# A change to a kernel

A Trainium2 kernel in raw Bass. Each change is traced through the code before it is run; then its result is given, and at the end why.

## The inputs

From the reference program:

~~~python
D_MODEL = 2048
BATCH = 1
SEQ = 256
DEPTH = 1
HEAD_DIM = 128
SB_HEADS = 8
DSA_HEADS = 8
IDX_HEADS = 16
IDX_DIM = 64
TOPK_MAX = 256
D_FF = 5632
CONV_WIDTH = 3
Q_BLOCK = 128
ROPE_THETA = 10000.0
NORM_EPS = 1e-6
N_MOD = 6
SB_WIDTH = SB_HEADS * HEAD_DIM
DSA_WIDTH = DSA_HEADS * HEAD_DIM
IDX_Q_WIDTH = IDX_HEADS * IDX_DIM
IN_SPLIT_SIZES = (SB_WIDTH, SB_WIDTH, SB_WIDTH, DSA_WIDTH, DSA_WIDTH, DSA_WIDTH,
                  IDX_Q_WIDTH, IDX_DIM, IDX_HEADS, D_MODEL, D_MODEL)
IN_WIDTH = 3 * SB_WIDTH + 3 * DSA_WIDTH + IDX_Q_WIDTH + IDX_DIM + IDX_HEADS + 2 * D_MODEL
N_META = 16
CONV_W = D_MODEL // 2
N_CONV_GROUPS = 16
CONV_K = 3
RWKV_W = D_MODEL // 2
HEAD_N = 64
N_RWKV_HEADS = RWKV_W // HEAD_N
DECAY_LORA = 96
AAA_LORA = 96
GATE_LORA = 256
FFN_K = 3
RMS_EPS = 1e-6
GN_EPS = 64e-5
DECAY_SCALE = math.exp(-0.5)
CONV_COLS = 3 * CONV_W
RWKV_COLS = 3 * RWKV_W + DECAY_LORA + AAA_LORA + GATE_LORA
IN_COLS = CONV_COLS + RWKV_COLS
def setup_inputs(seed=0):
    out = dict(first_inputs(seed))
    for name, value in second_inputs(seed + 1).items():
        if name != "x":
            out[name + "_2"] = value
    return out
def setup_inputs(seed=0):
    import zlib
    import numpy as np
    out = dict(_drawn_inputs(seed))
    spreads = {}
    factors = {'conv_b': 4.674,
     'w_decay_up_2': 8.0,
     'a_up_2': 3.4,
     'k_k_2': 8.0,
     'ln_x_w_2': 2.995,
     'ln_x_b_2': 7.735}
    for name, (base, spread) in spreads.items():
        noise = np.random.default_rng([zlib.crc32(name.encode()), seed]).standard_normal(out[name].shape)
        drawn = base * np.exp(spread * noise) if base else spread * noise
        out[name] = jnp.asarray(drawn.astype(out[name].dtype))
    for name, factor in factors.items():
        out[name] = (out[name] * factor).astype(out[name].dtype)
    return out
~~~

## The kernel

This version passes the check below. Parts that the changes do not touch are left out, as marked.

~~~python
import math
from contextlib import ExitStack
import numpy as np
import concourse.bass as bass
from concourse import mybir
F32 = mybir.dt.float32
F32R = mybir.dt.float32r
I32 = mybir.dt.int32
ACT = mybir.ActivationFunctionType
ALU = mybir.AluOpType
AX = mybir.AxisListType.X
P = 128
D = 2048
WORK = 18432
KD = D // P
T = 256
META = 16
NT = META + T
F = 5632
KF = F // P
HD = 128
IDX_HEADS = 16
IDX_D = 64
TOPK = 64
UNIT = 256
KH = KD // 2
SLOT = KH * UNIT
NSLOT = 4
# ... lines 29 to 54 left out
KW = W // P
# ... lines 56 to 62 left out
RW_OFF = 3 * W
LORA_OFF = RW_OFF + 3 * W
# ... lines 65 to 71 stand in the diff
LEVELS = [2, 4, 8, 16, 32]
META_LEVELS = 3
CONSTS = [("ident", P), ("tri", P), ("heads", P), ("past", 384), ("seen", 384), ("invf", 2), ("sign", 2), ("pick", 30),
          ("causal", P), ("first", C), ("first_turned", C), ("halves", C)] + [(f"level{b}", C) for b in LEVELS]
ADA_SLOTS = 4
STREAM = [("ga", 1, 16, 4, 1), ("sb", 4, 6, 3, 1), ("ki", 1, 2, 2, 3), ("qi", 1, 8, 4, 1), ("dsa", 4, 6, 3, 1),
# ... lines 78 to 80 left out
PLAN = {p[0]: p for p in STREAM}
AFTER = {a[0]: b[0] for a, b in zip(STREAM, STREAM[1:])}
UP_I = PLAN["up"][1]
# ... lines 84 to 86 left out
    if phase in CROSSED and first(i) and u < 4:
# ... lines 88 to 90 left out
    return 2 if phase in CROSSED and first(i) and s == 0 else 2 * s + 1
def offsets(table):
    at, where = 0, {}
# ... lines 94 to 98 left out
    count, before = [0] * NSLOT, {}
    for name, iters, units, slots, dmas in STREAM:
        before[name] = list(count)
# ... lines 102 to 105 left out
    count, before = 0, {}
    for name, iters, units, _, _ in STREAM:
        before[name] = count
# ... lines 109 to 112 left out
def first(i):
    return isinstance(i, int) and i == 0
class Steps:
    def __init__(self, eng, sem):
        self.eng, self.sem, self.base, self.i, self.per, self.n = eng, sem, 0, 0, 0, 0
    def begin(self, i, per=None):
# ... lines 119 to 131 left out
        self.base, self.i, self.per, self.n = self.base + count * self.per, 0, 0, 0
    def mark(self, ins):
        self.n += 1
        ins.then_inc(self.sem, 1)
    def wait(self):
        self.eng.wait_ge(self.sem, self.base + self.i * self.per + self.n)
# ... lines 138 to 140 left out
def repeat(eng, count, body):
    body(0)
    if count > 1:
        with eng.Fori(1, count) as i:
            body(i)
# ... lines 146 to 152 left out
def build(nc, A, out):
    before, unit0 = landed_before(), units_before()
    with ExitStack() as ctx:
        cursor = [SBUF_START]
        def sb(name, shape, dt=F32, at=None):
            where = cursor[0] if at is None else at
            t = nc.alloc_sbuf_tensor_at(name, shape, dt, offset=where, align_bytes=32)
            if at is None:
                cursor[0] += -(-4 * int(np.prod(shape[1:])) // 32) * 32
            return t
        def sem(name):
            return ctx.enter_context(nc.semaphore(name))
        bank = ctx.enter_context(nc.psum_tensor("bank", [P, 8, 512], F32))
        ring = sb("ring", [P, NSLOT, SLOT])
        whi_at = cursor[0]
        whi = sb("whi", [P, 2, SLOT], F32R)
        wlo = sb("wlo", [P, 2, SLOT], F32R)
        res = sb("res", [P, KD, NT])
        hx_at = cursor[0]
# ... lines 172 to 178 stand in the diff
        cw, cwidth = offsets(CONSTS)
        params = sb("params", [P, pwidth])
        consts = sb("consts", [P, cwidth])
# ... lines 182 to 187 stand in the diff
        sq = sb("sq", [P, KD, NT], at=hx_at + 4 * KD * NT)
        rms = sb("rms", [P, NT], at=xs_at + 4 * 4 * NT)
# ... lines 190 to 192 left out
        epsc = sb("epsc", [P, 2])
# ... lines 194 to 207 left out
        def param(name, a=None, b=None):
            lo, hi = pw[name]
            return params[:, lo:hi] if a is None else params[:, lo + a:lo + (a + 1 if b is None else b)]
        def pcol(name, i):
            lo, _ = pw[name]
            return params[:, bass.ds(i + lo, 1)] if not isinstance(i, int) else params[:, lo + i:lo + i + 1]
        def const(name):
            lo, hi = cw[name]
            return consts[:, lo:hi]
# ... lines 217 to 233 left out
        def weights(slot, k, n):
            return ring[:, slot, 0:k * n].rearrange("p (k n) -> p k n", k=k)
# ... lines 236 to 242 stand in the diff
        tile_done = sem("tile_done")
        h_scaled, h_hi, h_lo, h_meta = sem("h_scaled"), sem("h_hi"), sem("h_lo"), sem("h_meta")
# ... lines 245 to 253 left out
        act_step, dve_step = sem("act_step"), sem("dve_step")
        ones_set = sem("ones_set")
        stored = sem("stored")
        squared, summed, rooted = (sem(n) for n in ("squared", "summed", "rooted"))
# ... lines 258 to 269 left out
        c_landed, c_ready = sem("c_landed"), sem("c_ready")
        b_copied, x_read = sem("b_copied"), sem("x_read")
# ... lines 272 to 277 stand in the diff
            sem(n) for n in ("cum_done", "exps_done", "feat_done", "zeroed", "nb_done", "nb_ready", "kb_done", "kb_ready",
                             "nt_done", "tt_set", "g_set"))
# ... lines 280 to 288 left out
        evac = {n: sem(f"{n}_evac") for n in ("ki", "qi", "up", "rkv", "lora", "conv2", "mix2", "up2")}
        def arrived(eng, phase, u, i):
            _, _, units, slots, dmas = PLAN[phase]
            n = 16 * dmas
            eng.wait_ge(landed[u % slots], before[phase][u % slots] + n * (u // slots + 1) + i * (n * (units // slots)))
        def multiplied(eng, phase, u, i):
            eng.wait_ge(used, twice(phase, u, i) + 2)
        def twice(phase, u, i):
            return i * (2 * PLAN[phase][2]) + 2 * (unit0[phase] + u)
        def half_of(t, u, h, n):
            return t[:, u % 2, h * SLOT // 2:(h * SLOT + n) // 2]
        def round_half(phase, u, i, h, n=SLOT):
            if h == 0:
                arrived(nc.scalar, phase, u, i)
            if unit0[phase] or u >= 2 or not isinstance(i, int) or i:
                nc.scalar.wait_ge(used, twice(phase, u, i) + (h - 3))
            nc.scalar.activation(half_of(whi, u, h, n), ring[:, u % PLAN[phase][3], h * n // 2:(h + 1) * n // 2], ACT.Copy)\
                .then_inc(hi_done, 1)
        def round_unit(phase, u, i, n=SLOT):
            for h in range(2):
                round_half(phase, u, i, h, n)
        def rest_half(phase, u, i, h, n=SLOT):
            nc.vector.wait_ge(hi_done, twice(phase, u, i) + (h + 1))
            nc.vector.tensor_tensor(half_of(wlo, u, h, n), ring[:, u % PLAN[phase][3], h * n // 2:(h + 1) * n // 2],
                                    half_of(whi, u, h, n).bitcast(F32), ALU.subtract).then_inc(lo_done, 1)
        def rest_unit(phase, u, i, n=SLOT):
            for h in range(2):
                rest_half(phase, u, i, h, n)
        def is_split(pe, phase, u, h, i):
            pe.wait_ge(lo_done, twice(phase, u, i) + (h + 1))
        KI_N = KH * 144
        def first_half_read(eng, phase):
            eng.wait_ge(used, twice(phase, PLAN[phase][2] - 1, PLAN[phase][1] - 1) + 1)
        def all_read(eng, phase):
            multiplied(eng, phase, PLAN[phase][2] - 1, PLAN[phase][1] - 1)
# ... lines 324 to 335 left out
        def x_number(phase, u, i):
            return i * PLAN[phase][2] + (xunit0[phase] + u)
# ... lines 338 to 356 left out
        def threefold(out_ap, a, b, start, stop):
            kw = dict(skip_group_check=True)
            nc.tensor.matmul(out_ap, a[0], b[0], start=start, stop=False, **kw)
            nc.tensor.matmul(out_ap, a[0], b[1], start=False, stop=False, **kw)
            return nc.tensor.matmul(out_ap, a[1], b[0], start=False, stop=stop, **kw)
# ... lines 362 to 450 left out
        def pick_heads(j):
            return const("pick")[:, 14 - 2 * j:14 - 2 * j + RH]
# ... lines 453 to 459 stand in the diff
            eng.drain().then_inc(phase_done, stands_for)
            if meet:
                eng.wait_ge(phase_done, 3 * n)
        @block.sync
        def _(sp):
            def ada_row(u):
                f = u % 2 * KD + u // 2
                return feature_major(A["w_ada_turned"])[:, f:f + 1, :]
            sp.dma_start(c_all, A["c_rows"]).then_inc(c_landed, 16)
            def load_ada(u):
                if u >= ADA_SLOTS:
                    sp.wait_ge(ada_used, u - ADA_SLOTS + 1)
# ... lines 472 to 480 stand in the diff
                    sp.wait_ge(lo_done, twice("ga", k - NSLOT, 0) + 2)
                sp.dma_start(weights(k % NSLOT, 1, D), feature_major(A["w_in"])[:, k:k + 1, GATE_OFF:GATE_OFF + D])\
# ... lines 483 to 486 left out
                if k == 4:
                    sp.dma_start(consts[:], A["consts"]).then_inc(consts_in, 16)
            sp.wait_ge(ada_used, 2 * KD)
            sp.dma_start(posi, A["pos"]).then_inc(consts_in, 16)
            free = [(lo_done, twice("ga", KD - NSLOT + s, 0) + 2) for s in range(NSLOT)]
            def phase(name, units):
                _, count, per, slots, _ = PLAN[name]
                def read(u, i):
                    return lo_done, twice(name, u, i) + 2
                def body(i):
                    for u in range(per):
                        if first(i) and u < slots:
                            if free[u] is not None:
                                sp.wait_ge(*free[u])
                        else:
                            sp.wait_ge(*read(u - slots, i))
                        for dst, src in units(u, i):
                            sp.dma_start(dst, src).then_inc(landed[u % slots], 16)
# ... lines 505 to 553 left out
            sp.wait_ge(*free[3])
            sp.dma_start(ring[0:LORA, 3, 0:W], A["w_decay_up_2"]).then_inc(lora_landed, 16)
            sp.dma_start(ring[0:LORA, 3, W:2 * W], A["a_up_2"]).then_inc(lora_landed, 16)
            phase("conv2", halves_of("conv2", w2, lambda s: s * W, UNIT))
            sp.wait_ge(loraup_tiles, 2 * KW)
            sp.dma_start(weights(3, 2, W), feature_major(A["g_up_2"])).then_inc(lora_landed, 16)
            free[3] = (gate_tiles, KW)
            free[0] = free[1] = (tok_done, 4)
            def mix_units(u, i):
                v = feature_major(A["w_out_2"])[:, 2 * u:2 * u + 2, :]
                return [(weights(u % NSLOT, 2, W), v[:, :, i * W:(i + 1) * W])]
# ... lines 565 to 577 stand in the diff
                    ready(k)
                squares_made["act"] += 1
                nc.scalar.activation(sq[:, k, 0:n], src(k), ACT.Square).then_inc(squared, 1)
        def load_root_table():
            n = norms["act"]
            nc.scalar.activation(root_table[:, n:n + 1], epsc[:, 0:1], ACT.Sqrt)
        def norm_root(act, n):
            norms["act"] += 1
            act.wait_ge(summed, norms["act"])
            nc.scalar.activation(rms[:, 0:n], bank[:, 0, 0:n], ACT.Sqrt, scale=1.0 / D, bias=epsc[:, 0:1]).then_inc(rooted, 1)
        def norm_pe(pe, n, free=None, free_squares=1, added=False):
            if free:
                pe.wait_ge(*free)
            made = squares_made["pe"]
            squares_made["pe"] += KD
            ks = [0] + list(range(KD // 2, KD)) if added else list(range(KD))
            for k in ks:
                pe.wait_ge(squared, made + max(KD // 2 + 1 if added else free_squares, k + 1))
                last = nc.tensor.matmul(bank[:, 0, 0:n], ones[:], sq[:, k, 0:n], start=k == 0, stop=k == KD - 1)
            last.then_inc(summed, 1)
        def norm_inverse(dve, n, step):
            norms["dve"] += 1
            dve.wait_ge(rooted, norms["dve"])
            step(nc.vector.reciprocal(rms[:, 0:n], rms[:, 0:n]))
# ... lines 602 to 621 left out
        x1 = res[:, :, META:NT]
# ... lines 623 to 625 left out
        def _(pe):
# ... lines 627 to 696 left out
            def sb(i):
                if not first(i):
                    pe.wait_ge(q_read, i)
                project("sb", 0, i, False, 0)
                if not first(i):
                    sb_scores(i)
                project("sb", 1, i, False, 1)
                if not first(i):
                    sb_sums(i)
                    pe.wait_ge(v_read, i)
                project("sb", 2, i, True, 2)
                if not first(i):
                    sb_values(i)
# ... lines 710 to 860 left out
            def pair_of_tiles(phase, s, i, rhs, width, free, wide=False, between=None):
                for quarter in range(4):
                    quarter_of_pair(phase, s, 2 * s + quarter // 2, quarter, i, rhs, width, free, wide)
                    if between:
                        between(quarter)
# ... lines 866 to 875 left out
            def linear(phase, src, free=None, sums=None):
                _, count, per, _, _ = PLAN[phase]
                def body(i):
                    def bank_free(q):
                        if not first(i):
                            if free:
                                free(i, q)
                            else:
                                pe.wait_ge(evac[phase], i * per + (q + 1 - per))
                    if first(i):
                        for u in range(4):
                            s, half = pair_of(phase, u, i)
                            for quarter in (2 * half, 2 * half + 1):
                                quarter_of_pair(phase, s, u, quarter, i, *src(s)[0:2], bank_free, src(s)[2])
# ... lines 890 to 896 stand in the diff
                def body(i):
                    for u in range(per):
                        pe.wait_ge(x_lo, x_number(phase, u, i) + 1)
                        b = [xs[:, u % 2, n, 0:T] for n in range(2)]
                        for h in range(2):
                            is_split(pe, phase, u, h, i)
                            for m in range(h * KW, (h + 1) * KW):
                                if first(i) and u == 0 and m % 2 == 0:
                                    bank_free(m // 2)
                                last = threefold(bank[:, m // 2, (m % 2) * T:(m % 2 + 1) * T],
                                                 [x[:, u % 2, m * P:(m + 1) * P] for x in (whi, wlo)], b,
                                                 first(i) and u == 0 and m % 2 == 0, False)
                            last.then_inc(used, 1)
                repeat(pe, count, body)
# ... lines 911 to 917 left out
            norm_pe(pe, T, free=(tile_done, TOLD["wo"] + 2))
# ... lines 919 to 1283 left out
            linear("up2", lambda s: (hx[:, :, :, META - HALO:NT], T + HALO, False) if s % 2 == 0 else
                   (hx[:, :, :, META:NT], T, True), sums=2)
            phase_end(pe, 21, meet=False)
            def pair_read(b):
                if b // 2 % 2 == 0:
# ... lines 1289 to 1297 stand in the diff
            step = Steps(act, act_step)
# ... lines 1299 to 1307 stand in the diff
            act.wait_ge(rms_ready, 1)
            def modulation(k):
                act.wait_ge(ada_used, 2 * k + 2)
                nc.scalar.activation(mod[:, 0, k:k + 1], mod[:, 0, k:k + 1], ACT.Identity, bias=param("b_ada", k))
                step(nc.scalar.activation(gain[:, 0, k:k + 1], mod[:, 1, k:k + 1], ACT.Identity, scale=param("g_mix", k),
                                          bias=mod[:, 2, k:k + 1]))
# ... lines 1314 to 1476 left out
            def by_rows_act(phase, src, made):
                _, count, per, _, _ = PLAN[phase]
                def body(i, last):
                    if first(i):
                        act.wait_ge(*made)
                    for u in range(2, per):
                        round_x(phase, u, i, src(u, i))
                        round_unit(phase, u, i)
                    for u in range(2):
                        if not last:
                            round_x(phase, u, i + 1, src(u, i + 1))
                            round_unit(phase, u, i + 1)
                    if last and phase in AFTER:
                        round_unit(AFTER[phase], 0, 0)
                        round_half(AFTER[phase], 1, 0, 0)
                rotated(act, count, body)
            by_rows_act("wo", lambda u, i: [tile(mergedT, i * 4 + u)], (merged, KD))
            load_root_table()
            square_tiles(T, range(KD), lambda k: x1[:, k, :], lambda k: act.wait_ge(tile_done, TOLD["wo"] + k + 1))
# ... lines 1496 to 1500 left out
            def linear_act(phase, read, roots=None, then=None):
                _, count, per, _, _ = PLAN[phase]
                def body(i, last):
                    crossed = phase in CROSSED and first(i)
                    if crossed:
# ... lines 1506 to 1509 left out
                        round_unit(phase, 5, i)
# ... lines 1511 to 1517 stand in the diff
                            if last and then:
                                if then == "down":
# ... lines 1520 to 1525 left out
            def up(s, i):
# ... lines 1527 to 1529 left out
                for t in range(2):
                    q = 2 * s + t
                    nc.scalar.activation(cv[:, q, 0:T], bank[:, q, T:2 * T], ACT.Copy).then_inc(rest_copied, 1)
                for t in range(2):
                    q = 2 * s + t
                    f = 4 * i + (2 * (s // 2) + t + (KF if s % 2 else 0))
                    act.wait_ge(joined, i * 8 + (q + 1))
                    nc.scalar.activation(cv[:, q, 0:T], us[:, q, :], ACT.Identity, scale=pcol("conv_w", 4 * KF + f),
                                         bias=pcol("conv_b", f)).then_inc(tap_done, 1)
                if s % 2:
# ... lines 1540 to 1546 stand in the diff
            nc.scalar.activation(hhi[:, :, 0:META], hT[:, :, 0:META], ACT.Copy).then_inc(h_meta, 1)
            by_rows_act("down", lambda u, i: [tile(actT, i * 4 + u)], (acted, KF))
            phase_end(act, 10, meet=False)
            def hand_raw(ready, src, dst, g, then=None):
                for f in range(KD):
                    act.wait_ge(tile_done, ready + f + 1)
                    nc.scalar.activation(dst(hhi, f), src(f), ACT.Copy, scale=g[:, f:f + 1]).then_inc(h_hi, 1)
                    nc.scalar.activation(dst(tok_squares, f), src(f), ACT.Square).then_inc(tok_squared, 1)
# ... lines 1555 to 1591 left out
            def beside_conv2(k):
# ... lines 1593 to 1601 left out
                if 7 <= k < 7 + 2 * KW:
# ... lines 1603 to 1605 left out
                    nc.scalar.activation((lw, aa)[u][:, j, :], bank[:, 6 + (n + 1) % 2, 0:NT], ACT.Sigmoid,
                                         bias=param(("w0", "a0")[u], j)).then_inc(loraup_evac, 1)
# ... lines 1608 to 1717 left out
                def src(u):
                    return [yconv[:, k, MIX_AT:NT] if k < KW else zr[:, k - KW, MIX_AT:NT] for k in (2 * u, 2 * u + 1)]
# ... lines 1720 to 1747 left out
            def up2(s, i):
                if s == 0 and not first(i):
                    act.wait_ge(evac["up2"], i * 8)
                if s % 2 == 0:
                    for t in range(2):
                        act.wait_ge(gate_scaled, i * 4 + (s + t + 1))
                        nc.scalar.activation(cv[:, 2 * s + t, 0:T], cv[:, 2 * s + t + 2, HALO:T + HALO], ACT.Copy,
                                             scale=pcol("conv_ffn", 4 * i + (s + t + 2 * KF))).then_inc(tap_done, 1)
                else:
                    multiplied(act, "up2", last_unit("up2", s, i), i)
                    for t in range(2):
                        nc.scalar.activation(us[:, 2 * s + t, :], bank[:, 2 * s + t, T:2 * T], ACT.Copy).then_inc(rest_copied, 1)
                    for t in range(2):
                        act.wait_ge(evac["up2"], i * 8 + (2 * s - 2 + t + 1))
                        nc.scalar.activation(sa[:, s - 1 + t, :], cv[:, 2 * s - 2 + t, 0:T], ACT.Silu).then_inc(silu_done, 1)
            linear_act("up2", up2, roots=2, then="down2")
            phase_end(act, 21, meet=False)
# ... lines 1765 to 1773 stand in the diff
            step = Steps(dve, dve_step)
            nc.vector.memset(epsc[:, 0:1], EPS)
            nc.vector.memset(epsc[:, 1:2], GN_EPS)
# ... lines 1777 to 1799 left out
            def ada_sum(u):
                dve.wait_ge(ada_landed[u % ADA_SLOTS], 16 * (u // ADA_SLOTS + 1))
                row = ada_tile(u)
                nc.vector.scalar_tensor_tensor(row, row, 1.0, c_all, ALU.mult, ALU.mult,
                                               accum_out=mod[:, u % 2, u // 2:u // 2 + 1]).then_inc(ada_used, 1)
            def scale_tile(k):
                nc.vector.tensor_tensor(hT[:, k, 0:T], x1[:, k, :], rms[:, 0:T], ALU.mult).then_inc(h_scaled, 1)
            ada_sum(0)
            ada_sum(1)
# ... lines 1809 to 1815 stand in the diff
                rest_unit("ga", k, 0)
                if k == 0:
# ... lines 1818 to 1829 stand in the diff
            rest_unit("sb", 1, 0)
# ... lines 1831 to 1836 left out
            def late_sum(before, j, c, cs, at, ring_=late_ring):
                n = j % NSLOT
                dve.wait_ge(late_landed[n], before * (16 // NSLOT) + 16 * (j // NSLOT + 1))
                to = late_sums[:, c, at:at + 1] if isinstance(at, int) else late_sums[:, c, bass.ds(at, 1)]
                nc.vector.scalar_tensor_tensor(ring_[:, n, :], ring_[:, n, :], 1.0, cs, ALU.mult, ALU.mult,
                                               accum_out=to).then_inc(late_used, 1)
# ... lines 1843 to 2080 left out
            def by_rows_dve(phase, src, beside=None):
                _, count, per, _, _ = PLAN[phase]
                def body(i, last):
                    for u in range(2, per):
                        rest_x(phase, u, i, src(u, i))
                        rest_unit(phase, u, i)
                        if beside:
                            beside(i, *((3 * u - 6, 3 * u - 3) if last else (2 * u - 4, 2 * u - 2)))
                    for u in range(2):
                        if not last:
                            rest_x(phase, u, i + 1, src(u, i + 1))
                            rest_unit(phase, u, i + 1)
                            if beside:
                                beside(i, 2 * u + 4, 2 * u + 6)
                    if last and phase in AFTER:
                        rest_unit(AFTER[phase], 0, 0)
                    if last and beside:
                        beside(i, 6, 8)
# ... lines 2099 to 2107 left out
            by_rows_dve("wo", lambda u, i: [tile(mergedT, i * 4 + u)], beside=late_wo)
# ... lines 2109 to 2124 left out
            def linear_dve(phase, read, inverses=None, then=None, beside=None):
                _, count, per, _, _ = PLAN[phase]
                def body(i, last):
                    step.begin(i)
                    crossed = phase in CROSSED and first(i)
                    if crossed:
# ... lines 2131 to 2135 left out
                        for s in range(2):
                            read(s, i)
# ... lines 2138 to 2144 stand in the diff
                            if last and then:
                                for u in range(2):
# ... lines 2147 to 2181 left out
            def late_beside(s, i, last):
# ... lines 2183 to 2187 left out
                per, row0 = {0: ((0, 0, 4, 4), 0), UP_I - 2: ((3, 3, 3, 3), 10), UP_I - 1: ((4, 4, 4, 0), 13)}[i]
# ... lines 2189 to 2193 left out
            step(nc.vector.tensor_scalar(mod[:, 5, :], mod[:, 5, :], 1.0, None, ALU.add))
            phase_end(dve, 9, meet=False)
            gf, gp, gm = param("g_final"), param("g_pre_mix"), param("g_pre_ffn")
            nc.vector.tensor_tensor(twice_scaled[:], gf, gp, ALU.mult)
            nc.vector.tensor_tensor(gf_squared[:], gf, gf, ALU.mult)
# ... lines 2199 to 2205 stand in the diff
            nc.vector.tensor_tensor(hlo[:, :, 0:META], hT[:, :, 0:META], hhi[:, :, 0:META].bitcast(F32), ALU.subtract)
            by_rows_dve("down", lambda u, i: [tile(actT, i * 4 + u)])
# ... lines 2208 to 2264 left out
                    nc.vector.scalar_tensor_tensor(x1[:, k, :], x1[:, k, :], param("g_final", k), first_inverse, ALU.mult, ALU.mult)\
# ... lines 2266 to 2390 left out
            def features(g):
                for p in range(2):
                    i = 2 * (g - 1) + p
                    ins = nc.vector.scalar_tensor_tensor(rkr[:, p, :], zr[:, i, :], param("r_k", i), zr[:, KW + i, :], ALU.mult, ALU.mult)
# ... lines 2395 to 2421 left out
                step(nc.vector.tensor_tensor(Gs[g % 2], NLs[g % 2][:, :, C:P], over(const("first"), 8), ALU.mult))
# ... lines 2423 to 2432 left out
            def take_qt(g):
                dve.wait_ge(q_done, g)
                for s in range(2):
                    ins = nc.vector.tensor_tensor(QT[:, s, :, :], bank[:, 6 + s, 0:T].rearrange("p (q t) -> p q t", q=4),
                                                  over(const("halves"), 4), ALU.add)
                ins.then_inc(q_ready, 1)
            def take_r2(g):
                dve.wait_ge(r2_done, g)
                for s in range(2):
                    ins = nc.vector.tensor_tensor(R2[:, s, :, :].rearrange("p (a b) t -> p a b t", a=2),
# ... lines 2443 to 2453 left out
            def take_bonus(g):
                dve.wait_ge(bonus_done, g)
                for p in range(2):
                    i = 2 * (g - 1) + p
                    ins = nc.vector.tensor_tensor(lw[:, i, :], zr[:, 2 * KW + i, :], bank[:, bonus_bank(g, p), 0:NT], ALU.mult)
# ... lines 2459 to 2520 left out
            def gate_y(js):
                for n in range(js.start, js.stop + 1):
                    if n < js.stop:
                        dve.wait_ge(kk_scaled, KW + n + 1)
                        step.wait()
                        ins = nc.vector.scalar_tensor_tensor(y_tail[:, n, :], y_tail[:, n, :], param("ln_b", n), lw[:, n, MIX_AT:NT],
# ... lines 2527 to 2550 left out
                def src(u):
                    return [yconv[:, k, MIX_AT:NT] if k < KW else zr[:, k - KW, MIX_AT:NT] for k in (2 * u, 2 * u + 1)]
# ... lines 2553 to 2586 left out
            def add_mixed(at):
                if at < KD:
                    ins = nc.vector.scalar_tensor_tensor(mixT[:, at, MIX_AT:NT], mixT[:, at, MIX_AT:NT], param("g_post_mix", at), rms[:, 0:NMIX],
# ... lines 2590 to 2607 left out
            def up2(s, i):
                if s % 2 == 0:
# ... lines 2610 to 2622 left out
                    for t in range(2):
                        q = 2 * s + t
                        nc.vector.scalar_tensor_tensor(cv[:, q, 0:T], cv[:, q + 2, 0:T], pcol("conv_ffn", 4 * i + (s + t)),
                                                       cv[:, q, 0:T], ALU.mult, ALU.add).then_inc(evac["up2"], 1)
                else:
                    for t in range(2):
# ... lines 2629 to 2633 left out
                        dve.wait_ge(silu_done, i * 4 + (KF + s - 1 + t + 1))
                        nc.vector.tensor_tensor(tile(actT, i * 4 + (s - 1 + t)), sa[:, s - 1 + t, :],
                                                us[:, q, :], ALU.mult).then_inc(evac["up2"], 1)
# ... lines 2637 to 2662 stand in the diff
            pool.wait_ge(phase_done, 3 * 2)
            def late_loads(before, count, row, starts=False, ring_=late_ring):
# ... lines 2665 to 2718 left out
        at = np.arange(P) % d
# ... lines 2720 to 2734 left out
def by_feature(a):
    return np.ascontiguousarray(a.reshape(-1, P).T)
def tokens_by_feature(a):
    return np.ascontiguousarray(a.T.reshape(-1, P, a.shape[0]).transpose(1, 0, 2))
def kernel(**inputs):
# ... lines 2740 to 2743 left out
    def lora_column(a):
        return np.concatenate([a, np.zeros(P - LORA, a.dtype)]).reshape(P, 1)
    pieces = {
# ... lines 2747 to 2753 stand in the diff
        "r_k": by_feature(x["r_k_2"]), "ln_w": by_feature(x["ln_x_w_2"]), "ln_b": by_feature(x["ln_x_b_2"]),
        "conv_ffn": by_feature(x["conv_ffn_2"]),
    }
    arrays = {
        "params": np.ascontiguousarray(np.concatenate([pieces[n] for n, _ in PARAMS], axis=1)),
        "consts": constant_block(),
        "pos": np.ascontiguousarray(np.broadcast_to(x["positions"].reshape(1, T), (P, T))),
# ... lines 2761 to 2766 stand in the diff
    arrays["w_oab"] = np.ascontiguousarray(np.concatenate([x["w_o"][0], x["w_a"][0], x["w_b"][0]], axis=0))
    for name in ("w_in_2", "w_decay_up_2", "a_up_2", "g_up_2", "w_out_2", "w_gate_up_2", "w_down_2"):
# ... lines 2769 to 2775 stand in the diff
~~~

## The check

Each version is built for the chip and then run in the instruction-level simulator with its race detector on. The run must end, and the outputs must be finite and agree with the reference within bounds. A version can fail by a data race, a semaphore race, a deadlock, NaN or inf, wrong values, a read of memory that it has not written, or a refusal by the build. The simulator fills memory that was never written with NaN and refuses most reads of bytes that still belong to an earlier tile.

## Change 1, to the kernel above

~~~diff
--- before.py
+++ after.py
@@ -65,7 +65,7 @@
 GD_OFF = LORA_OFF + 2 * LORA
 PARAMS = [("b_ada", 6 * KD), ("g_mix", KD), ("g_ffn", KD), ("g_final", KD),
           ("conv_w", 3 * 2 * KF), ("conv_b", 2 * KF),
-          ("g_pre_mix", KD), ("g_post_mix", KD), ("g_pre_ffn", KD), ("g_post_ffn", KD),
+          ("g_pre_mix", KD), ("g_post_mix", KD), ("g_pre_ffn", KD),
           ("conv_w2", 3 * KW), ("mu_rkv", 3 * KW), ("mu_gd", 2), ("mu_wd", 1), ("mu_ad", 1),
           ("w0", KW), ("a0", KW), ("k_k", KW), ("k_a", KW), ("r_k", KW), ("ln_w", KW), ("ln_b", KW),
           ("conv_ffn", 3 * KF)]
@@ -172,7 +172,9 @@
         hx = sb("hx", [P, KD, 2, NT], F32R)
         hhi, hlo = hx[:, :, 0, :], hx[:, :, 1, :]
         hT = sb("hraw", [P, KD, 2, NT], at=hx_at)[:, :, 1, :]
-        fT = sb("fT", [P, KD, NT], at=hx_at)
+        weighed = sb("weighed", [P, 8, 512], at=hx_at)
+        g_rows = sb("g_rows", [P, D], at=hx_at + 4 * 8 * 512)
+        f_squares = sb("f_squares", [P, 4, 512], at=hx_at + 4 * 8 * 512 + 4 * D)
         mats = sb("mats", [P, 2 * KD * NT], at=hx_at)
         spare = sb("spare", [P, 4 * SLOT], at=whi_at)
         pw, pwidth = offsets(PARAMS)
@@ -182,6 +184,7 @@
         ones = sb("ones", [P, P])
         mod = sb("mod", [P, 6, KD])
         gain = sb("gain", [P, 2, KD])
+        f_sums, f_means, f_inverse = mod[:, 0, 0:8], mod[:, 1, 0:2], mod[:, 2, 0:2]
         xs_at = cursor[0]
         xs = sb("xs", [P, 2, 2, 2 * NT], F32R)
         xhi, xlo = xs[:, :, 0, :], xs[:, :, 1, :]
@@ -236,7 +239,7 @@
         def parts(u, k, n):
             return tuple(w[:, u % 2, 0:k * n].rearrange("p (k n) -> p k n", k=k) for w in (whi, wlo))
         params_in, consts_in = sem("params_in"), sem("consts_in")
-        x_landed, meta_landed = [sem(f"x_landed{q}") for q in range(4)], sem("meta_landed")
+        x_loaded = sem("x_loaded")
         landed = [sem(f"landed{s}") for s in range(NSLOT)]
         hi_done, lo_done, used = sem("hi_done"), sem("lo_done"), sem("used")
         x_hi, x_lo = sem("x_hi"), sem("x_lo")
@@ -272,6 +275,7 @@
         tok_squared, tok_summed, tok_rooted, tok_scaled, z_ready, gate_scaled = (
             sem(n) for n in ("tok_squared", "tok_summed", "tok_rooted", "tok_scaled", "z_ready", "gate_scaled"))
         c_copied, own_done, lora_ready = (sem(n) for n in ("c_copied", "own_done", "lora_ready"))
+        res_turned, turned_back, f_done, f_squared = (sem(n) for n in ("res_turned", "turned_back", "f_done", "f_squared"))
         kk_squared, kk_summed, kk_floored, kk_rooted, kk_inverse, kk_spread, kk_scaled = (
             sem(n) for n in ("kk_squared", "kk_summed", "kk_floored", "kk_rooted", "kk_inverse", "kk_spread", "kk_scaled"))
         cum_done, exps_done, feat_done, zeroed, nb_done, nb_ready, kb_done, kb_ready, nt_done, tt_set, g_set = (
@@ -453,7 +457,7 @@
         def all8(x):
             return x.rearrange("p a t -> p (a t)")
         SCALE = HD ** -0.5
-        TOLD = {name: n * KD for n, name in enumerate(("wo", "down", "g_final", "mixed", "down2", "result"))}
+        TOLD = {name: n * KD for n, name in enumerate(("wo", "down", "g_final", "mixed", "result"))}
         gate_store = nc.dram_tensor("gate_store", (P, KD, T), F32).ap()
         block = ctx.enter_context(nc.Block())
         def phase_end(eng, n, meet=True, stands_for=1):
@@ -472,9 +476,7 @@
                 sp.dma_start(ada_tile(u).unsqueeze(1), ada_row(u)).then_inc(ada_landed[u % ADA_SLOTS], 16)
             load_ada(0)
             load_ada(1)
-            for q in range(4):
-                k = slice(q * KD // 4, (q + 1) * KD // 4)
-                sp.dma_start(res[:, k, META:NT], A["xT"][:, k, :]).then_inc(x_landed[q], 16)
+            sp.dma_start(res[:, :, META:NT], A["xT"]).then_inc(x_loaded, 16)
             sp.dma_start(params[:], A["params"]).then_inc(params_in, 16)
             for k in range(KD):
                 if k >= NSLOT:
@@ -565,13 +567,23 @@
             phase("mix2", mix_units)
             phase("up2", up_units("up2", A["w_gate_up_2"]))
             phase("down2", row_units(A["w_down_2"]))
-            for q in range(4):
-                k = slice(q * KD // 4, (q + 1) * KD // 4)
-                sp.wait_ge(tile_done, TOLD["result"] + k.stop)
-                sp.dma_start(out[:, k, :], res[:, k, META:NT]).then_inc(stored, 16)
-            sp.wait_ge(stored, 4 * 16)
+            multiplied(sp, "up2", PLAN["up2"][2] - 1, PLAN["up2"][1] - 1)
+            sp.dma_start(g_rows[:], A["g_rows"]).then_inc(params_in, 16)
+            for b in range(8):
+                t, q = b // 4, b % 4
+                sp.wait_ge(tile_done, TOLD["result"] + b + 1)
+                sp.dma_start(out[:, t, q * 512:(q + 1) * 512], weighed[:, b, :]).then_inc(stored, 16)
+            sp.wait_ge(stored, 8 * 16)
         norms = {"act": 0, "pe": 0, "dve": 0}
         squares_made = {"act": 0, "pe": 0}
+        def take_turned(quarter, b, copy):
+            t, f = quarter // 2, 4 * (quarter % 2 * 2 + b)
+            return copy(x1[:, f:f + 4, t * P:(t + 1) * P], bank[:, 6 + b, :].rearrange("p (k d) -> p k d", k=4))
+        def row_made(eng, b):
+            if b in (5, 7):
+                eng.wait_ge(used, twice("down2", PLAN["down2"][2] - 1, PLAN["down2"][1] - 1) + (b - 3) // 2)
+            else:
+                eng.wait_ge(f_done, 6 * (KF - 1) + (1, 2, 3, 4, 5, None, 6)[b])
         def square_tiles(n, ks, src, ready=None):
             for k in ks:
                 if ready:
@@ -890,7 +902,36 @@
                             if u == 2 and sums:
                                 token_sums(sums)
                     for s in range(2 if first(i) else 0, per // 2):
-                        pair_of_tiles(phase, s, i, *src(s)[0:2], bank_free, wide=src(s)[2])
+                        pair_of_tiles(phase, s, i, *src(s)[0:2], bank_free, wide=src(s)[2],
+                                      between=turn_res if phase == "up2" and first(i) and s == 2 else None)
+                        if phase == "up2" and first(i) and s == 2:
+                            pe.wait_ge(turned_back, 8)
+                repeat(pe, count, body)
+            def turn_res(quarter):
+                if quarter == 0:
+                    pe.wait_ge(tok_rooted, 3)
+                else:
+                    pe.wait_ge(turned_back, 2 * quarter)
+                for b in range(2):
+                    for n in range(4):
+                        t, f = quarter // 2, 4 * (quarter % 2 * 2 + b) + n
+                        last = nc.tensor.transpose(bank[:, 6 + b, n * P:(n + 1) * P], x1[:, f, t * P:(t + 1) * P], const("ident"))
+                    last.then_inc(res_turned, 1)
+            def by_rows_to_tokens(phase, bank_free):
+                _, count, per, _, _ = PLAN[phase]
+                def body(i):
+                    for u in range(per):
+                        pe.wait_ge(x_lo, x_number(phase, u, i) + 1)
+                        for t in range(2):
+                            a = [xs[:, u % 2, n, t * P:(t + 1) * P] for n in range(2)]
+                            for q in range(4):
+                                if t == 0 and q % 2 == 0:
+                                    is_split(pe, phase, u, q // 2, i)
+                                if first(i) and u == 0:
+                                    bank_free(4 * t + q)
+                                last = threefold(bank[:, 4 * t + q, :], a, [x[:, u % 2, q * 512:(q + 1) * 512] for x in (whi, wlo)],
+                                                 first(i) and u == 0, False)
+                                last.then_inc(used if t == 1 and q % 2 else f_done, 1)
                 repeat(pe, count, body)
             def by_rows(phase, bank_free):
                 _, count, per, _, _ = PLAN[phase]
@@ -1289,9 +1330,8 @@
                     pe.wait_ge(gate_scaled, 40 + b // 4 * 2 + b % 2 + 1)
                 else:
                     pe.wait_ge(joined, UP_TILES + 40 + b // 4 * 2 + b % 2 + 1)
-            by_rows("down2", pair_read)
+            by_rows_to_tokens("down2", pair_read)
             phase_end(pe, 22, meet=False)
-            norm_pe(pe, T, free=(tile_done, TOLD["down2"] + 2), free_squares=2)
             phase_end(pe, 23)
         @block.scalar
         def _(act):
@@ -1299,9 +1339,9 @@
             act.wait_ge(c_landed, 16)
             nc.scalar.activation(c_all, c_all, ACT.Silu).then_inc(c_ready, 1)
             act.wait_ge(ones_set, 1)
+            act.wait_ge(x_loaded, 16)
             load_root_table()
-            square_tiles(T, range(KD), lambda k: x1[:, k, :],
-                         lambda k: act.wait_ge(x_landed[k // (KD // 4)], 16) if k % (KD // 4) == 0 else None)
+            square_tiles(T, range(KD), lambda k: x1[:, k, :])
             round_unit("ga", 0, 0)
             norm_root(act, T)
             act.wait_ge(params_in, 16)
@@ -1511,7 +1551,12 @@
                         read(0, i)
                         read(1, i)
                     for s in range(2 if crossed else 0, per // 2):
-                        if s < per // 2 - 1:
+                        if s == 2 and first(i) and phase == "up2":
+                            for quarter in range(4):
+                                act.wait_ge(res_turned, 2 * quarter + 1)
+                                take_turned(quarter, 0, lambda to, src: nc.scalar.activation(to, src, ACT.Copy)).then_inc(turned_back, 1)
+                                round_half(phase, 6 + quarter // 2, i, quarter % 2)
+                        elif s < per // 2 - 1:
                             round_unit(phase, 2 * s + 2, i)
                             round_unit(phase, 2 * s + 3, i)
                         else:
@@ -1540,7 +1585,7 @@
                     for t in range(2):
                         act.wait_ge(evac["up"], i * 8 + (2 * s - 2 + t + 1))
                         nc.scalar.activation(sa[:, s - 1 + t, :], cv[:, 2 * s - 2 + t, 0:T], ACT.Silu).then_inc(silu_done, 1)
-            act.dma_start(res[:, :, 0:META], A["metaT"]).then_inc(meta_landed, 16)
+            act.dma_start(res[:, :, 0:META], A["metaT"]).then_inc(x_loaded, 16)
             linear_act("up", up, then="down")
             phase_end(act, 9, meet=False)
             act.wait_ge(h_scaled, KD * handed["act"] + 1)
@@ -1765,9 +1810,15 @@
             by_rows_act("down2", lambda u, i: [tile(actT, i * 4 + u)], (evac["up2"], 2 * KF))
             phase_end(act, 22, meet=False)
             load_root_table()
-            square_tiles(T, range(KD), lambda f: bank[:, f // 2, (f % 2) * T:(f % 2 + 1) * T],
-                         lambda f: act.wait_ge(tile_done, TOLD["down2"] + f // 2 * 2 + 2))
-            norm_root(act, T)
+            for b in range(8):
+                t = b // 4
+                row_made(act, b)
+                nc.scalar.activation(f_squares[:, b % 4, :], bank[:, b, :], ACT.Square, accum_out=f_sums[:, b:b + 1]).then_inc(f_squared, 1)
+                if b % 4 == 3:
+                    act.wait_ge(f_squared, b + 1)
+                    step(nc.scalar.activation(f_squares[:, 0, 0:4], f_sums[:, 4 * t:4 * t + 4], ACT.Copy, accum_out=f_means[:, t:t + 1]))
+                    nc.scalar.activation(f_means[:, t:t + 1], f_means[:, t:t + 1], ACT.Sqrt, scale=1.0 / D, bias=epsc[:, 0:1])\
+                        .then_inc(rooted, 1)
             phase_end(act, 23)
         @block.vector
         def _(dve):
@@ -1809,7 +1860,7 @@
             dve.wait_ge(params_in, 16)
             nc.vector.scalar_tensor_tensor(mod[:, 2, :], param("b_ada", KD, 2 * KD), 1.0, param("g_mix"), ALU.add, ALU.mult)
             for k in range(KD):
-                if 0 < k < KD - 1:
+                if k + 1 < KD:
                     ada_sum(2 * k + 2)
                 if k:
                     scale_tile(k)
@@ -1818,12 +1869,12 @@
                     norms["dve"] += 1
                     dve.wait_ge(rooted, norms["dve"])
                     nc.vector.reciprocal(rms[:, 0:T], rms[:, 0:T]).then_inc(rms_ready, 1)
+                    ada_sum(3)
                     dve.wait_ge(rms_ready, 1)
                     scale_tile(0)
-                    ada_sum(2)
                 dve.wait_ge(h_hi, k + 1)
                 nc.vector.tensor_tensor(hlo[:, k, 0:T], hT[:, k, 0:T], hhi[:, k, 0:T].bitcast(F32), ALU.subtract).then_inc(h_lo, 1)
-                if k < KD - 1:
+                if 0 < k < KD - 1:
                     ada_sum(2 * k + 3)
             handed["dve"] += 1
             rest_unit("sb", 0, 0)
@@ -2138,7 +2189,12 @@
                             if beside:
                                 beside(s, i, last)
                     for s in range(2 if crossed else 0, per // 2):
-                        if s < per // 2 - 1:
+                        if s == 2 and first(i) and phase == "up2":
+                            for quarter in range(4):
+                                dve.wait_ge(res_turned, 2 * quarter + 2)
+                                take_turned(quarter, 1, nc.vector.tensor_copy).then_inc(turned_back, 1)
+                                rest_half(phase, 6 + quarter // 2, i, quarter % 2)
+                        elif s < per // 2 - 1:
                             rest_unit(phase, 2 * s + 2, i)
                             rest_unit(phase, 2 * s + 3, i)
                         else:
@@ -2199,7 +2255,7 @@
             lo = pw["mu_rkv"][0]
             nc.vector.tensor_scalar(omu[:], params[:, lo:lo + 28], -1.0, 1.0, ALU.mult, ALU.add)
             nc.vector.tensor_scalar(omka[:], param("k_a"), -1.0, 1.0, ALU.mult, ALU.add)
-            dve.wait_ge(meta_landed, 16)
+            dve.wait_ge(x_loaded, 32)
             meta_gain = gp.unsqueeze(2).to_broadcast([P, KD, META])
             nc.vector.tensor_tensor(hT[:, :, 0:META], res[:, :, 0:META], meta_gain, ALU.mult).then_inc(h_scaled, 1)
             dve.wait_ge(h_meta, 1)
@@ -2637,26 +2693,34 @@
             linear_dve("up2", up2, inverses=2, then="down2")
             phase_end(dve, 21, meet=False)
             by_rows_dve("down2", lambda u, i: [tile(actT, i * 4 + u)])
-            for f in range(KD):
-                if f == 0:
-                    first_half_read(dve, "down2")
-                if f == KW:
-                    all_read(dve, "down2")
-                nc.vector.tensor_scalar(fT[:, f, 0:T], bank[:, f // 2, (f % 2) * T:(f % 2 + 1) * T], param("g_post_ffn", f), None, ALU.mult)\
-                    .then_inc(tile_done, 1)
             phase_end(dve, 22, meet=False)
-            norm_inverse(dve, T, step)
-            factor = rms[:, 0:T].unsqueeze(1).to_broadcast([P, 4, T])
-            for n in range(5):
-                step.wait()
-                if n < 4:
-                    q = slice(4 * n, 4 * n + 4)
-                    last = nc.vector.tensor_tensor(fT[:, q, 0:T], fT[:, q, 0:T], factor, ALU.mult)
-                if n:
-                    q = slice(4 * n - 4, 4 * n)
-                    nc.vector.tensor_tensor(x1[:, q, :], x1[:, q, :], fT[:, q, 0:T], ALU.add).then_inc(tile_done, 4)
-                if n < 4:
-                    step.mark(last)
+            def weigh(b):
+                dve.wait_ge(f_squared, b + 1)
+                q = b % 4
+                step.mark(nc.vector.tensor_tensor(weighed[:, b, :], bank[:, b, :], g_rows[:, q * 512:(q + 1) * 512], ALU.mult))
+            def inverse(t):
+                dve.wait_ge(rooted, norms["dve"] + t + 1)
+                step(nc.vector.reciprocal(f_inverse[:, t:t + 1], f_means[:, t:t + 1]))
+            def finish(b):
+                t, q = b // 4, b % 4
+                w = weighed[:, b, :].rearrange("p (k d) -> p k d", k=4)
+                nc.vector.scalar_tensor_tensor(w, w, f_inverse[:, t:t + 1], x1[:, 4 * q:4 * q + 4, t * P:(t + 1) * P],
+                                               ALU.mult, ALU.add).then_inc(tile_done, 1)
+            dve.wait_ge(params_in, 32)
+            for b in range(4):
+                weigh(b)
+            inverse(0)
+            weigh(4)
+            finish(0)
+            weigh(5)
+            finish(1)
+            weigh(6)
+            finish(2)
+            weigh(7)
+            inverse(1)
+            finish(3)
+            for b in range(4, 8):
+                finish(b)
             phase_end(dve, 23)
         @block.gpsimd
         def _(pool):
@@ -2747,7 +2811,7 @@
         "b_ada": by_feature(x["b_ada"]), "g_mix": by_feature(x["g_mix"]),
         "g_ffn": by_feature(x["g_ffn"]), "g_final": by_feature(x["g_final"]), "conv_w": by_feature(x["conv_w"]),
         "conv_b": by_feature(x["conv_b"]), "g_pre_mix": by_feature(x["g_pre_mix_2"]), "g_post_mix": by_feature(x["g_post_mix_2"]),
-        "g_pre_ffn": by_feature(x["g_pre_ffn_2"]), "g_post_ffn": by_feature(x["g_post_ffn_2"]),
+        "g_pre_ffn": by_feature(x["g_pre_ffn_2"]),
         "conv_w2": by_feature(x["conv_w_2"]), "mu_rkv": by_feature(mu[:3 * W]), "mu_gd": by_feature(mu[3 * W + 2 * LORA:]),
         "mu_wd": lora_column(mu[3 * W:3 * W + LORA]), "mu_ad": lora_column(mu[3 * W + LORA:3 * W + 2 * LORA]),
         "w0": by_feature(x["w0_2"]), "a0": by_feature(x["a0_2"]), "k_k": by_feature(x["k_k_2"]), "k_a": by_feature(x["k_a_2"]),
@@ -2761,6 +2825,7 @@
         "xT": tokens_by_feature(x["x"][0]), "metaT": tokens_by_feature(x["meta_tokens_2"]),
     }
     arrays["c_rows"] = np.ascontiguousarray(np.broadcast_to(x["c"].reshape(1, D), (P, D)))
+    arrays["g_rows"] = np.ascontiguousarray(np.broadcast_to(x["g_post_ffn_2"].reshape(1, D), (P, D)))
     arrays["w_ada_turned"] = np.ascontiguousarray(x["w_ada"][0].T)
     for name in ("w_in", "w_up", "w_down"):
         arrays[name] = np.ascontiguousarray(x[name][0])
@@ -2769,7 +2834,7 @@
         arrays[name] = np.ascontiguousarray(x[name])
     nc = bacc.Bacc("TRN2", target_bir_lowering=False, num_devices=1)
     aps = {n: nc.dram_tensor(f"{n}_dram", a.shape, mybir.dt.from_np(a.dtype), kind="ExternalInput").ap() for n, a in arrays.items()}
-    out = nc.dram_tensor("out_dram", (P, KD, T), F32, kind="ExternalOutput").ap()
+    out = nc.dram_tensor("out_dram", (P, 2, D), F32, kind="ExternalOutput").ap()
     build(nc, aps, out)
     got = run_bass_kernel_spmd(nc, [{f"{n}_dram": a for n, a in arrays.items()}], core_ids=[0]).results[0]["out_dram"]
-    return np.ascontiguousarray(got.transpose(2, 1, 0)).reshape(1, T, D)
+    return np.ascontiguousarray(got.transpose(1, 0, 2)).reshape(1, T, D)
~~~

### Trace

1. The hunks in order.
- PARAMS loses `g_post_ffn`.
- `fT` goes. `weighed`, `g_rows` and `f_squares` alias `hx_at`; `f_sums`, `f_means`, `f_inverse` alias `mod`.
- Five x/meta semaphores become `x_loaded`; four new semaphores are made.
- TOLD loses "down2". SP loads x in one DMA, loads `g_rows`, and stores eight row blocks.
- `take_turned` and `row_made` are new. PE gets `turn_res` (banks 6, 7) and `by_rows_to_tokens` (banks 0 to 7), and drops the last `norm_pe`.
- ACT waits `x_loaded`, turns blocks at up2 s == 2, and squares banks with `accum_out`.
- DVE reorders `ada_sum`, turns blocks, and has a new tail.
- The host adds `g_rows` and reshapes `out`.

2. Aliased bytes. `hx` has 16*2*272*4 = 34816 bytes. `weighed` covers 0..16384, `g_rows` 16384..24576, `f_squares` 24576..32768. They are disjoint and inside. The cursor only shrinks, by 64 bytes of params. The semaphore count is unchanged: five removed, five added.

3. Can `g_rows` land on bytes that up2 still reads? SP first runs `multiplied(sp, "up2", 7, last)`, which needs the last up2 increment of `used`. PE matmuls complete in program order (TensorE page), so all `hx` reads are over. `weighed` and `f_squares` are written only after down2 products, which are later still on PE.

4. `params_in` now reaches 32. The early waits for 16 on ACT and DVE precede all of up2, and the second DMA is issued after up2's products, so it cannot meet them. DVE's `dve.wait_ge(params_in, 32)` needs both.

5. `x_loaded`: could the meta DMA satisfy `act.wait_ge(x_loaded, 16)`? ACT issues that DMA itself, after this wait, so the first 16 are x's. DVE's wait for 32 needs both transfers in full. PE and DVE reach x1 through `squared`, `summed` and `rooted`.

6. `ada_sum` order. Before the loop: 0, 1. At k=0: 2 at the top, 3 inside, none at the end. At k=1: 4, 5. At k=14: 30, 31. At k=15 none. The set and order match the old ones, so `ada_used` keeps its meaning for `modulation(k)`. Slots 2 and 3 need no release (`u >= ADA_SLOTS` is false). The SP lines that load them are left out, but loads 2 and 3 wait on nothing from DVE.

7. Turning, indices. Quarter 0: t=0, b=0 gives f 0..3, b=1 gives 4..7; quarter 1 gives 8..15; quarters 2 and 3 repeat for t=1. `take_turned` computes the same f and writes back exactly the blocks that PE read. The operands are fp32 with the fp32 `ident`, and the output is fp32 PSUM, 128 columns each, four per bank.

8. Turning, counts. After quarter 0, PE waits `tok_rooted` 3 and raises `res_turned` to 1, 2. ACT waits 1, DVE waits 2; each adds one to `turned_back`. Quarter 1 waits for 2, quarter 2 for 4, quarter 3 for 6, and 8 before s=3. Could ACT alone supply 2? Its second copy needs `res_turned` 3, which needs PE past the wait for 2. So every threshold requires both engines. The final 8 protects banks 6 and 7 before s=3 writes them, where `bank_free` does nothing on the first trip.

9. Does the interleaved rounding block? ACT's `round_half(6, 0)` waits `used` at twice(6)-3 = twice(4)+1, reached by PE's quarter 0, before the turn. Quarter 3 asks unit 7 half 1 for twice(5)+2, also reached. Units 4 and 5 were handled in the crossed part, so PE can reach these quarters. The increments of `tok_rooted` are in lines left out; whether its total reaches 3 at this point is not visible.

10. Does anyone still need feature-major x1? ACT's `hand_raw` makes `hhi` and the squares from it before the turn. PE has consumed all of `hx` and the token sums before quarter 0 of s=2 ends. No printed line later reads x1 until `finish`.

11. `by_rows_to_tokens`. The stationary operand is a 128x128 piece of `xs`; the moving one is 512 columns of a 2048-column unit. Output is `bank[:, 4t+q, :]`, one full 2 KiB bank, with start only on the first of 44 units. `is_split` comes at q=0 and q=2, the starts of the halves. `used` rises at t=1, q=1 and q=3, each after the last read of that half; `xs` is last read at the second. Other products give six `f_done` per unit.

12. `row_made`. On the last unit `f_done` is 258 + 1..4 for b=0..3, +5 for b=4, +6 for b=6; b=5 and b=7 use `used` +1 and +2. All agree with the issue order.

13. Bank release entering down2. `pair_read(b)` is keyed by bank and gets 4t+q = 0..7, as the old `m // 2` did. PE now needs banks 0..5 before the first `used`. Do ACT or DVE need that `used` before reading up2's last banks? Units 0 and 1 of down2 depend on up2's units 6 and 7 only; unit 2 is rounded in `by_rows_*`, after the reads. No cycle follows.

14. ACT tail. At b=3 `f_squared` 4 completes all four sums and their `f_squares` rows; `step` completes the Copy before Sqrt, and before b=4 reuses row 0. At b=7 the wait for 8 does the same. `load_root_table` keeps its column. `rooted` rises once per t, and DVE waits `norms["dve"]` +1 and +2.

15. DVE tail. `weigh(b)` reads bank b after ACT's square of it is complete, so there is no bank conflict; PE finished that bank earlier. `inverse(0)` waits for marks of weigh 0..3 and the reciprocal, covering finish 0, 1 and 2. `inverse(1)` covers weigh 4..7 before finish 3..7. Both scalar and in-place data are therefore landed.

16. Output. TOLD["result"] is now 64, matching the removed 16 increments. `finish` runs in order 0..7 and SP waits 64+b+1. The value is f*g*inv plus x1 with token on partitions and 4q+k, d as feature. `transpose(1, 0, 2)` gives token t*128+p. `stored` reaches 128.

17. Weighing. No fault appears in the printed lines. The riskiest new access is the in-place turn of x1 through banks 6 and 7; `pe.wait_ge(turned_back, 8)` closes the bank side. The remaining doubt is the unseen `tok_rooted` count and the bank of `token_sums`. The forecast is a pass.

Verdict before the run: it passes the check (chance of passing: 84 in 100).

### Result

The version passed the check. It also gave the right result on a Trainium2 chip.

## Why change 1 passed

A near version failed with a data race:

~~~text
RaceCondition: Single-core race (core 0)
READ(g_rows_56) without proper synchronization with prior op WRITE(g_rows_56) that updates c_landed to 64, but this READ only waited on c_landed >= 48. The prior op is SDMA packets on HWDGE queue of SP (qSPDynamicHW) engines 0,1,2,3,4,5,6,7,8,9,10,11,12,13,14,15 (#502 on engine 0).
Prior Instruction I-960 :  SP DMACopy wait:S[used]>=820 out=[dt.float32@g_rows_56_set:[[2048, 128], [1, 2048]]] in=[dt.float32@g_rows_dram_set:[[2048, 128], [1, 2048]]] queue=qSPDynamicHW mode=Copy oob_is_err=True cce_op=AluOpType.bypass single_packet=False ant_dge_precooked=True  update:S[c_landed]+=16
[cut]
~~~

From that version to this one:

~~~diff
--- before.py
+++ after.py
@@ -569,5 +569,5 @@
             phase("down2", row_units(A["w_down_2"]))
             multiplied(sp, "up2", PLAN["up2"][2] - 1, PLAN["up2"][1] - 1)
-            sp.dma_start(g_rows[:], A["g_rows"]).then_inc(c_landed, 16)
+            sp.dma_start(g_rows[:], A["g_rows"]).then_inc(params_in, 16)
             for b in range(8):
                 t, q = b // 4, b % 4
@@ -2707,5 +2707,5 @@
                 nc.vector.scalar_tensor_tensor(w, w, f_inverse[:, t:t + 1], x1[:, 4 * q:4 * q + 4, t * P:(t + 1) * P],
                                                ALU.mult, ALU.add).then_inc(tile_done, 1)
-            dve.wait_ge(c_landed, 32)
+            dve.wait_ge(params_in, 32)
             for b in range(4):
                 weigh(b)
~~~

The easiest place to break was the late load of `g_rows` by SP, read by DVE in `weigh`. DMA data is known to have landed only once the full increment has arrived. So the awaited value must be one that the earlier DMAs on that semaphore cannot supply.

In the passing version the printed increments of `params_in` are 16 from the `params` load and 16 from `sp.dma_start(g_rows[:], A["g_rows"]).then_inc(params_in, 16)`. `dve.wait_ge(params_in, 32)` therefore needs both. The earlier waits for 16 come long before the second load is issued, so it cannot meet them.

The near version counted the same load on `c_landed` and waited for 32. The message says that the `g_rows` write brings `c_landed` to 64, so 48 came from earlier DMAs: 16 from `c_rows`, the rest in lines left out. A wait for 32 was already met without `g_rows`, and even the strongest wait the checker credits, 48, does not cover it. The reader is likely the `tensor_tensor` in `weigh(0)`; the message names only the write. The message decides the near fault.

The write side holds through `multiplied(sp, "up2", ...)`, printed in the message as `S[used]>=820`: up2's matmuls have finished with `hx`, whose bytes `g_rows` takes.

The trace in hindsight. The forecast was right. Step 4 decided it: `params_in` reaches 32 only with both loads. Step 3 closes the overwrite of `hx`.

Step 10 is false in "PE has consumed all of `hx`" before quarter 0 of s=2 ends: the later pairs and trips of `linear("up2", ...)` still read `hx`, as step 3 itself assumes. The case for turning x1 does not need those words.

Recounted and right: 34816 bytes, `used` at twice(4)+1, `f_done` 258 plus 1 to 6, `TOLD["result"]` 64, `stored` 128.

Left-out lines carried step 9 (`CROSSED`, the rounding of unit 4, the total of `tok_rooted`), part of step 10, step 13, and the behaviour of `step` in steps 14 and 15. The pass settles the open doubt over `tok_rooted` and the bank of `token_sums`.

To carry over. When a late DMA is counted on a semaphore that earlier DMAs also raise, add up every increment before it and check that the reader, or an engine whose later signal the reader waits for, waits for that sum plus the new 16. Check as well that no earlier wait can be met by the new increment.
